# A change to a kernel

A Trainium2 kernel in raw Bass. Each change is traced through the code before it is run; then its result is given, and at the end why.

## The inputs

From the reference program:

~~~python
D_MODEL = 2048
BATCH = 1
SEQ = 256
DEPTH = 1
MEM_LEN = 256
MEM_HEADS = 4
MEM_HEAD_DIM = D_MODEL // MEM_HEADS
SC_W = D_MODEL // 4
SC_K = 3
RW_HEAD_DIM = 64
RW_W = D_MODEL // 4
RW_HEADS = RW_W // RW_HEAD_DIM
RW_LORA_W = 96
RW_LORA_A = 96
RW_LORA_G = 256
RW_DECAY_SCALE = math.exp(-0.5)
RW_LN_EPS = 64e-5
RET_HEADS = 4
RET_DK = 128
RET_DV = 2 * RET_DK
RET_CHUNK = 128
RET_LN_EPS = 1e-5
NSA_HEADS = 8
NSA_KV_HEADS = 2
NSA_DH = 64
NSA_GROUP = NSA_HEADS // NSA_KV_HEADS
CMP_LEN = 32
CMP_STRIDE = 16
CMP_HIDDEN = 256
SEL_BLOCK = 64
SEL_TOP = 16
WINDOW = 512
Q_BLOCK = 128
FFN_DIM = 5632
FFN_K = 3
ROPE_THETA = 10000.0
EPS = 1e-6
N_BRANCH = 4
SC_SIZES = (SC_W, SC_W, SC_W)
RW_SIZES = (RW_W, RW_W, RW_W, RW_LORA_W, RW_LORA_A, RW_LORA_G)
RET_SIZES = (RET_HEADS * RET_DK, RET_HEADS * RET_DK, RET_HEADS * RET_DV, RET_HEADS * RET_DV)
NSA_SIZES = (NSA_HEADS * NSA_DH,) + (NSA_KV_HEADS * NSA_DH,) * 6 + (NSA_HEADS * 3,)
GATE_SIZES = (D_MODEL,) * N_BRANCH
~~~

The reference program's inputs, by name, type and shape:

~~~text
x: float32 [1, 256, 2048]
mem: float32 [1, 256, 2048]
positions: int32 [1, 256]
ln_mix_pre: float32 [1, 2048]
ln_mix_post: float32 [1, 2048]
ln_mem_q: float32 [1, 2048]
ln_mem_kv: float32 [1, 2048]
ln_mem_post: float32 [1, 2048]
ln_ffn_pre: float32 [1, 2048]
ln_ffn_post: float32 [1, 2048]
w_in: float32 [1, 2048, 16088]
sc_conv: float32 [1, 3, 512]
rw_mu: float32 [1, 1984]
rw_w0: float32 [1, 512]
rw_w2: float32 [1, 96, 512]
rw_a0: float32 [1, 512]
rw_a2: float32 [1, 96, 512]
rw_g2: float32 [1, 256, 512]
rw_k_k: float32 [1, 512]
rw_k_a: float32 [1, 512]
rw_r_k: float32 [1, 8, 64]
rw_lnx_g: float32 [1, 512]
rw_lnx_b: float32 [1, 512]
nsa_cmp_pos: float32 [1, 2, 32, 64]
nsa_cmp_w1: float32 [1, 2, 2048, 256]
nsa_cmp_w2: float32 [1, 2, 256, 64]
w_branch: float32 [1, 2560, 2048]
w_out: float32 [1, 2048, 2048]
mem_wq: float32 [1, 2048, 2048]
mem_wkv: float32 [1, 2048, 4096]
mem_wo: float32 [1, 2048, 2048]
ffn_w_up: float32 [1, 2048, 11264]
ffn_conv_w: float32 [1, 3, 11264]
ffn_conv_b: float32 [1, 11264]
ffn_w_down: float32 [1, 5632, 2048]
~~~

## The kernel

This version passes the check below. Parts that the changes do not touch are left out, as marked.

~~~python
import math
from contextlib import ExitStack
import numpy as np
import concourse.bass as bass
from concourse import mybir
D = 2048
T = 256
P = 128
KT = D // P
MEM_HEADS, MEM_DH = 4, 512
RW_TILES, RW_CH = 4, 64
NCH = T // RW_CH
# ... lines 13 to 15 left out
NCMP = (T - 32) // 16 + 1
# ... lines 17 to 23 left out
def constant_columns():
    p = np.arange(P)
    i = np.arange(P)[None, :]
    cols = {}
    cols["ident"] = np.eye(P)
    rot = np.zeros((P, P))
    for m in range(P):
        rot[(m + 64) % P, m] = -1.0 if m < 64 else 1.0
    cols["rot128"] = rot
    rot = np.zeros((P, P))
# ... lines 34 to 36 left out
    cols["rot64"] = rot
    cols["ones64"] = (p[:, None] // 64 == i // 64).astype(float)
    cols["ones128"] = np.ones((P, P))
    for g in range(2):
        cols[f"dup{g}"] = (p[:, None] == 64 * g + i % 64).astype(float)
    s, t = (p % 64)[:, None], np.arange(64)[None, :]
    cols["strict"] = (s < t).astype(float)
    cols["incl"] = (s <= t).astype(float)
    for n in range(6):
        b = 1 << n
# ... lines 47 to 52 stand in the diff
    cols["cmp_neg"] = np.where(seen, 0.0, NEG)
    cols["cmp_seen"] = seen.astype(float)
    cols["inv_ret"] = (1.0 / 10000.0 ** np.linspace(0.0, 1.0, 64))[p % 64][:, None]
    cols["inv_nsa"] = (10000.0 ** (-np.arange(0, 64, 2) / 64.0))[p % 32][:, None]
    return cols
def decay_table():
    d = np.arange(T)[None, :] - np.arange(P)[:, None]
    out = []
    for h in range(RET_HEADS):
        lg = math.log(1.0 - 2.0 ** (-5.0 - h))
        dec = np.where(d >= 0, np.exp(np.maximum(d, 0) * lg), 0.0) * 128 ** -0.5
        out += [dec, dec[:, :P]]
    return np.concatenate(out, 1).astype(np.float32)
def build_constants():
    cols = constant_columns()
    at, out = {}, 0
    for k, v in cols.items():
        at[k] = (out, v.shape[1])
        out += v.shape[1]
    return np.concatenate([v for v in cols.values()], 1).astype(np.float32), at
# ... lines 73 to 76 left out
VEC_AT = {}
for _n, _c in VEC:
    VEC_AT[_n] = (sum(c for _, c in VEC[:len(VEC_AT)]), _c)
NVEC = sum(c for _, c in VEC)
GROUPS, GROUP_CHUNKS = 4, 21
MIX = ([("rw", i) for i in (4, 5, 6, 7, 0, 1, 2, 3, 8, 9, 10, 11)] + [("zw", 0), ("za", 0), ("rw", 12), ("rw", 13)]
       + [("sc", i) for i in range(12)] + [("kv", i) for i in range(6)] + [("cmp", i) for i in range(4)]
       + [("q", i) for i in range(4)]
       + [("rq", i) for i in range(4)] + [("rk", i) for i in range(4)] + [("rv", i) for i in range(8)]
       + [("rg", i) for i in range(8)])
M_GATES = len(MIX)
for _g in range(GROUPS):
    MIX += [("gate", 16 * _g + i) for i in range(16)] + [("br", 5 * _g + i) for i in range(5)]
NMIX = len(MIX)
# ... lines 91 to 97 stand in the diff
          (14, 16, P, ("rw", 13)))
SCALED = [("shift", 0), ("shift", 1), ("shift", 2), ("shift", 3), ("shift", 4), ("sc", 0), ("sc", 1), ("sc", 2), ("sc", 3),
          ("kv", 0), ("kv", 1), ("q", 0), ("rq", 0), ("rk", 0), ("rg", 0), ("rg", 1)]
SCALED = {key: n + 1 for n, key in enumerate(SCALED)}
def split_at(m, h):
    return 2 * m + h + 1 if m >= 2 else 2 * h + m + 1
M_WOUT = NMIX
# ... lines 105 to 119 left out
def program(nc, A, const_dram, decay_dram, const_at, out):
    f32, i32 = mybir.dt.float32, mybir.dt.int32
    ALU, ACT, AX = mybir.AluOpType, mybir.ActivationFunctionType, mybir.AxisListType
    MUL, ADD, SUB, MAX, MIN = ALU.mult, ALU.add, ALU.subtract, ALU.max, ALU.min
    ctx = ExitStack()
    with ctx:
        def sb(name, shape, dt=f32):
            return ctx.enter_context(nc.sbuf_tensor(name, shape, dt))
        sems = {}
        def sem(name):
            if name not in sems:
                sems[name] = ctx.enter_context(nc.semaphore(name))
            return sems[name]
# ... lines 133 to 145 left out
        def partr(a, *dims):
            return part(a, *dims, dt=mybir.dt.float32r)
        raw = part(0, 2, 2, 8, P)
        wsplit = [partr(8192, 2, 8, P), partr(10240, 2, 8, P), partr(4096, 2, 8, P), partr(6144, 2, 8, P)]
        H = partr(12288, KT, 2 * T)
        trig = part(20480, 2, 2, T)
        cross = part(21504, 2, T)
        gsig = part(22016, T)
        arena = part(22272, 27600)
        def cc(name):
            a, n = const_at[name]
            return cst[:, a:a + n]
        def vv(name, i=0, n=1, rows=P):
            a, _ = VEC_AT[name]
            return vec[0:rows, a + i:a + i + n]
        def slab(a, n, t=None):
            ap = arena[:, a:a + n]
            return ap if t is None else ap.rearrange("p (i t) -> p i t", t=t)
        bank = ctx.enter_context(nc.psum_tensor("bank", [P, 2, 512], f32))
        big = bank[:, :, 0:T]
        sm = ctx.enter_context(nc.psum_tensor("sm", [P, 6, 512], f32))
        A0 = 22272
        xT, sq0 = slab(8208, 4096, T), slab(12304, 4096, T)
        kmul = slab(17424, 1024).rearrange("p (a b t) -> p a b t", a=2, b=2)
        ones = slab(22288, 128)
        posf, posi = slab(23056, 256), part(A0 + 23312, T, dt=i32)
        zp = slab(0, 4112, 257)
        Z = slab(4112, 4096, T)
        sA = [slab(1024 * i, 1024) for i in range(4)]
        sB = [slab(8208 + 1024 * i, 1024) for i in range(4)]
        QR = slab(12304, 2048).rearrange("p (g two t) -> p g two t", two=2, t=64)
        sD = [slab(14352 + 1024 * i, 1024) for i in range(2)]
        sE = [slab(16400 + 1024 * i, 1024) for i in range(3)]
        scb = slab(19472, 1536).rearrange("p (b s t) -> p b s t", b=2, t=T)
        sct = slab(21008, 256)
        kvr = slab(21264, 1536, T)
        qn = slab(23056, 1024, T)
        kx = slab(24080, 2048).rearrange("p (b g h t) -> p b g h t", b=2, g=2, h=2)
        lora = slab(24080, 2048, 512)
        obr_sc = slab(26128, 1024, T)
        cw2k, cw2v = slab(27152, 256, P), slab(27408, 128, 64)
        vtok = slab(6160, 512).rearrange("p (b s c) -> p b s c", b=2, s=2)
# ... lines 188 to 194 stand in the diff
        sig, cs, dW = sA[0:3]
        aa = slab(21264, 1024)
        gl, kk, tmp, bonus = sB
        Bd, Cd = sD
        Zr, Zk, Zv, Zl = [slab(4112 + 1024 * i, 1024) for i in range(4)]
# ... lines 200 to 207 left out
        hidK = small[:, 80:140].rearrange("p (k c) -> p k c", k=2)
# ... lines 209 to 220 left out
        rv = slab(12304, 2048).rearrange("p (s c) -> p s c", s=2)
# ... lines 222 to 254 left out
        def y_done(quad, n):
            return (sem("half_used"), 2 * (M_DOWN + 11 * quad + 10) + 2) if n else (sem("y_mm"), quad + 1)
        block = ctx.enter_context(nc.Block())
        @block.sync
        def _(sp):
            def load_x(q):
                sp.dma_start(xT[:, 4 * q:4 * q + 4, :], A["xT"][:, 4 * q:4 * q + 4, :]).then_inc(sem(f"x_loaded{q}"), 16)
            hl, split = [sem(f"half_loaded{i}") for i in range(4)], sem("lo_done")
            def load(m, w, at):
                cols = w.shape[1]
# ... lines 265 to 299 left out
            for j in range(KT):
                load(M_WOUT + j, A["w_out"][j], one)
                if j == 1:
                    sp.wait_ge(sem("half_used"), 2 * (M_WOUT - 3) + 2)
                    sp.dma_start(memn, A["memT"]).then_inc(sem("mem_loaded"), 16)
                if j == 3:
                    sp.wait_ge(sem("half_used"), 2 * (M_WOUT - 3) + 2)
# ... lines 307 to 322 left out
        def _(pe):
            outd, half_used, lo_done = sem("chunk_out"), sem("half_used"), sem("lo_done")
            def columns_of(pair, s):
                return bank[:, s, :] if pair == 0 else sm[:, 2 * pair - 2 + s, :]
            def token_half(n, h, s, x, k0, dst, first, last):
                w = wsplit[(2 * n + h) % 4].rearrange("p l k c -> p l (k c)").rearrange("p l (k c) -> p l k c", c=4 * P)
                pe.wait_ge(lo_done, 2 * n + h + 1)
                for j in range(2):
                    k = k0 + 2 * h + j
                    xh, xl = x[:, k, s * P:(s + 1) * P], x[:, k, T + s * P:T + (s + 1) * P]
                    pe.matmul(dst, xh, w[:, 0, j, :], start=first and h == 0 and j == 0, stop=False,
                              skip_group_check=True)
                    pe.matmul(dst, xh, w[:, 1, j, :], start=False, stop=False, skip_group_check=True)
                    mm = pe.matmul(dst, xl, w[:, 0, j, :], start=False, stop=last and h == 1 and j == 1,
                                   skip_group_check=True)
                return mm
            def retention_values(n, step):
# ... lines 340 to 345 left out
                for h, s in order:
                    if c == 0 and h == 0:
                        pe.wait_ge(outd, first - 1 + 4 * quad + s)
                    mm = token_half(n, h, s, H, 4 * c, bank[:, s, :], c == 0, c == 3)
                    if s == 1:
                        mm.then_inc(half_used, 1)
                    elif c == 3 and h == 1:
                        mm.then_inc(sem("rv_first"), 1)
            def gate_half(n, h):
                g, i = divmod(MIX[n][1], 16)
                unit, c = divmod(i, 4)
                for s in range(2):
                    if c == 0 and h == 0:
                        if g == 0 and unit == 0:
                            pe.wait_ge(outd, M_GATES - 1 + s)
# ... lines 361 to 368 left out
                    mm = token_half(n, h, s, H, 4 * c, columns_of(unit, s), c == 0, c == 3)
                mm.then_inc(half_used, 1)
            def branch_half(n, h):
                g, b = divmod(MIX[n][1], 5)
# ... lines 373 to 379 left out
                mm.then_inc(half_used, 1)
            def merged_turned(g):
                pe.wait_ge(sem("merged"), g + 1)
                for k in range(4):
                    for s in range(2):
                        c = k % 2 * T + s * P
# ... lines 386 to 391 stand in the diff
                    retention_values(n, h)
                    return
                if what == "gate":
                    gate_half(n, h)
                    return
# ... lines 397 to 406 stand in the diff
                for term in ("high", "low") if h == 0 else ("low", "high"):
# ... lines 408 to 422 stand in the diff
                w = wsplit[2 * n + q // 2]
                for k in range(4 * q, 4 * q + 4):
                    pe.matmul(bank[:, n, :], w[:, 0, k % 8, :], H[:, k, :], start=k == 0, stop=False, skip_group_check=True)
            def first_low(n, h):
                pe.wait_ge(lo_done, split_at(n, h))
                for k in range(8 * h, 8 * h + 8):
                    mm = pe.matmul(bank[:, n, T:2 * T], wsplit[2 * n + h][:, 1, k % 8, :], H[:, k, 0:T], start=False,
                                   stop=h == 1 and k == 15, skip_group_check=True)
                return mm
            at_half = [4]
            def go(n, h=0):
                while at_half[0] < 2 * n + h:
                    mix_half(*divmod(at_half[0], 2))
                    at_half[0] += 1
            def sumsq(src, need, first, done, tiles=KT):
                for k in range(tiles):
# ... lines 439 to 564 left out
            def nsa_dup():
                pe.wait_ge(sem("scaled"), SCALED["kv", 0])
# ... lines 567 to 570 left out
                mm.then_inc(sem("nsa_dup_mm"), 1)
            def nsa_rot_k():
                pe.wait_ge(sem("scaled"), SCALED["kv", 1])
# ... lines 574 to 591 left out
            def nsa_cmp_out():
                pe.wait_ge(sem("nsa_hid"), 1)
# ... lines 594 to 604 left out
            def nsa_rot_kc():
                pe.wait_ge(sem("nsa_ready"), 2)
                pe.matmul(sm[:, 4, 64:94], cc("rot64"), kc0, start=True, stop=True).then_inc(sem("nsa_rope_mm"), 1)
# ... lines 608 to 647 left out
            def unit_pv(u):
# ... lines 649 to 656 left out
                for h in range(2):
# ... lines 658 to 660 left out
                    mm = pe.matmul(sm[r, 4 + q % 2, P:T], vtok[:, b, 1, 64 * g:64 * g + 64],
                                   pT[:, 512 + h * P:512 + (h + 1) * P], start=False, stop=False,
                                   skip_group_check=True)
                if b == 1:
                    mm = pe.matmul(sm[:, 4 + q % 2, 0:T], vcx[:, g, :], pcT[:, q, :], start=False, stop=True,
                                   skip_group_check=True)
# ... lines 667 to 695 left out
            for q in range(4):
# ... lines 697 to 699 left out
                if q == 1:
                    first_low(0, 0).then_inc(half_used, 1)
            first_low(0, 1).then_inc(half_used, 1)
            first_low(1, 0).then_inc(half_used, 1)
            first_low(1, 1).then_inc(half_used, 1)
# ... lines 705 to 769 left out
            rw_chunk_b(2)
            go(37, 1)
            rw_chunk_c(2)
            go(38)
# ... lines 774 to 779 stand in the diff
            nsa_cmp_out()
            go(40)
            rw_mean()
            go(40, 1)
# ... lines 784 to 825 left out
            def low_products(m, h, at, x, k0, n, dst, stop):
                pe.wait_ge(lo_done, at(2, 2 * m + h + 1))
# ... lines 828 to 832 left out
            def products(m, at, x0, k0, n0, x1, k1, n1, dst, start=True, stop=True, split=None):
# ... lines 834 to 836 left out
                low_products(m, 0, at, x0, k0, n0, dst, False).then_inc(half_used, 1)
# ... lines 838 to 840 left out
                high_products(m, 1, at, x1, k1, n1, dst, False, stop).then_inc(half_used, 1)
# ... lines 842 to 847 left out
            def quarter(m, q, x):
                w, o, b = wsplit[(2 * m + q // 2) % 4], q % 2 * 4, bank[:, m % 2, :]
                pe.wait_ge(lo_done, 2 * m + q // 2 + 1)
# ... lines 851 to 856 left out
            def two_chunks(m, x, ready, base, between):
                pe.wait_ge(prod_out, m - R_OFF - 1)
                pe.wait_ge(ready, base + 2)
                half(m, 0, x, start=True).then_inc(half_used, 1)
# ... lines 861 to 868 left out
                quarter(m, 3, x).then_inc(half_used, 1)
                quarter(m + 1, 3, x).then_inc(half_used, 2)
# ... lines 871 to 874 left out
            def y_norm(value):
                pe.wait_ge(sem("y_acc"), value)
                pe.matmul(sm[:, 5, 0:T], cc("ones128"), acc, start=True, stop=True).then_inc(sem("norm_mm"), 1)
# ... lines 878 to 890 left out
            def values_half(quad, c, h, s):
# ... lines 892 to 895 left out
                pe.wait_ge(lo_done, 2 * m + h + 1)
# ... lines 897 to 903 left out
                if s != V_FIRST:
                    mm.then_inc(half_used, 1)
# ... lines 906 to 958 left out
            pe.matmul(sm[:, 5, 0:T], cc("ones128"), sq[:, 1, :], start=False, stop=True).then_inc(sem("norm_mm"), 1)
            for q in range(4):
                pe.wait_ge(sem("stream_split"), 12 + q + 1)
                for c in range(2):
# ... lines 963 to 965 left out
                    if q % 2 == 0:
                        pe.wait_ge(lo_done, 2 * m + q // 2 + 1)
                    w = wsplit[(2 * m + q // 2) % 4]
                    for k in range(4 * q, 4 * q + 4):
                        pe.matmul(bank[:, m % 2, :], w[:, 0, k % 8, :], X1[:, k, :], start=k == 0, stop=False,
                                  skip_group_check=True)
# ... lines 972 to 974 left out
                    if q == 1 and c == 0:
                        mm.then_inc(half_used, 1)
                    elif q == 3:
                        mm.then_inc(half_used, 1 + c)
# ... lines 979 to 986 left out
            def down_half(quad, c, h, s):
# ... lines 988 to 999 left out
                pe.wait_ge(lo_done, 2 * m + h + 1)
# ... lines 1001 to 1006 left out
                if s != FIRST:
                    mm.then_inc(half_used, 1)
# ... lines 1009 to 1023 left out
        def _(act):
            outd = sem("chunk_out")
            act.sem_inc(sem("prod_out"), 2)
            act.dma_start(vec[:, :], A["vec"]).then_inc(sem("gains_loaded"), 16)
            cp, idt = ACT.Copy, ACT.Identity
# ... lines 1029 to 1035 left out
            half_loaded, half_used = [sem(f"half_loaded{i}") for i in range(4)], sem("half_used")
            one = lambda k, v: v
            def high(m, h, at, n=8):
                act.wait_ge(half_loaded[2 * (m % 2) + h], at(8, 16 * (m // 2 + 1)))
                if m >= 2:
                    act.wait_ge(half_used, at(2, 2 * m + h - 3))
                act.activation(wsplit[(2 * m + h) % 4][:, 0, 0:n, :], raw[:, m % 2, h, 0:n, :], cp)                    .then_inc(sem("hi_done"), 1)
            def x_high(q):
                act.wait_ge(sem(f"x_loaded{q}"), 16)
                for k in range(4 * q, 4 * q + 4):
                    act.activation(H[:, k, 0:T], xT[:, k, :], cp, scale=vv("ln_mix_pre", k)).then_inc(sem("hsplit_high"), 1)
# ... lines 1047 to 1053 left out
            x_high(3)
            for q in range(4):
                act.activation(sq0[:, 4 * q:4 * q + 4, :], xT[:, 4 * q:4 * q + 4, :], ACT.Square) \
                   .then_inc(sem("x_sq"), 1)
# ... lines 1058 to 1064 stand in the diff
                    g, unit = i // 16, i // 4 % 4
                    if g == 0 and unit == 3:
                        act.wait_ge(sem("obr_split"), 1)
                    elif unit == 0:
                        act.wait_ge(sem("merged"), g)
                    for s in range(2):
                        z = bank[:, s, :] if unit == 0 else sm[:, 2 * unit - 2 + s, :]
# ... lines 1072 to 1082 stand in the diff
                    k, z = divmod(at_half[0], 2)
                    at_half[0] += 1
                    if z == 0:
                        if k:
                            high(k + 1, 1, one)
                    else:
                        high(k + 2, 0, one)
                        mix_cross(k)
            def trig_sin():
                act.wait_ge(sem("trig_arg"), 1)
                act.activation(trig[:, :, :, :], trig[:, :, :, :], ACT.Sin).then_inc(sem("trig_ready"), 1)
            def rw_kk():
                act.wait_ge(sem("rw_mixed"), 1)
                for i in range(4):
                    mm = act.activation(s4(kk)[:, i, :], s4(Zk)[:, i, :], cp, scale=vv("rw_k_k", i))
# ... lines 1098 to 1125 left out
            def rw_gout():
                act.wait_ge(sem("rw_g_mm"), 1)
                act.activation(gl, sm[:, 0:2, :].rearrange("p b t -> p (b t)"), cp).then_inc(sem("rw_g_out"), 1)
            def wide(b, w=64):
                return sm[:, b:b + 2, :].rearrange("p b (g t) -> p (b g) t", t=w)
            def rw_v_out():
                act.wait_ge(sem("rw_s_mm"), 4)
                act.activation(g16(Vt), wide(2), cp).then_inc(sem("rw_v_out"), 1)
            def rw_c_out():
                act.wait_ge(sem("rw_s_mm"), 6)
                act.activation(g16(Ct), wide(2), cp).then_inc(sem("rw_s4_out"), 1)
# ... lines 1137 to 1139 left out
            def rw_rhs_out(c):
                act.wait_ge(sem("rw_rhs_mm"), c + 1)
                act.activation(q2(X0), quad(0, 0), cp).then_inc(sem("rw_rhs_out"), 1)
            def rw_y_out(c):
                act.wait_ge(sem("rw_y_mm"), c + 1)
                for b in range(2):
                    mm = act.activation(g16(Yc).rearrange("p (i c) t -> p i c t", c=4)[:, 2 * b:2 * b + 2, c, :],
                                        sm[:, b, 128:256].rearrange("p (j t) -> p j t", t=64), cp)
# ... lines 1148 to 1154 left out
            def nsa_kx():
                act.wait_ge(sem("zeroed"), 5)
                act.wait_ge(sem("nsa_dupk_mm"), 1)
                for h in range(2):
                    r = slice(64 * h, 64 * h + 64)
                    for b in range(2):
                        mm = act.activation(kx[r, b, :, h, :], sm[r, 4 + b, :].rearrange("p (g t) -> p g t", g=2), cp)
                mm.then_inc(sem("nsa_kx"), 1)
            def nsa_vt():
# ... lines 1164 to 1170 stand in the diff
                    mm = act.activation(vcx[r, :, 64 * h:64 * h + 64],
# ... lines 1172 to 1185 stand in the diff
            def nsa_pcT():
                act.wait_ge(sem("nsa_cmpT_mm"), 1)
                act.activation(pcT, sm[0:64, 4:6, :].rearrange("p b (q t) -> p (b q) t", t=T), cp) \
                   .then_inc(sem("nsa_pcT"), 1)
# ... lines 1190 to 1200 left out
            def unit_pT(u):
# ... lines 1202 to 1205 left out
                act.activation(pT[:, 512:768], sm[:, 3, 0:256], cp).then_inc(sem("nsa_pT"), 1)
                if u % 2 == 0 and u:
                    unit_o(u // 2 - 1)
            def unit_o(q):
                act.wait_ge(sem("nsa_pv_mm"), 2 * q + 2)
                act.activation(obr_nsa[:, q, :], sm[:, 4 + q % 2, 0:T], cp).then_inc(sem("nsa_o"), 1)
            def obr_high(src, n, x, name, need):
                act.wait_ge(sem(name), need)
                act.activation(X2[:, x:x + n, 0:T], src, cp).then_inc(sem("obr_high"), 1)
# ... lines 1215 to 1313 left out
            def cross_out(m, at, b):
                act.wait_ge(half_used, at(2, 2 * m + 2))
                act.activation(cross[:, b, :], bank[:, b, T:2 * T], cp).then_inc(sem("cross_out"), 1)
# ... lines 1317 to 1365 left out
            def turned(h):
                act.wait_ge(sem("ma_T_mm"), h + 1)
                act.activation(pmT[:, h % 2].rearrange("p s t -> p (s t)"), sm[:, 2, :], cp).then_inc(sem("ma_pT"), 1)
# ... lines 1369 to 1372 left out
            def values_out(quad, n):
# ... lines 1374 to 1376 left out
                else:
                    act.wait_ge(half_used, 2 * (M_MV + 4 * quad + 3) + 2)
# ... lines 1379 to 1402 left out
            def y_weighted(k):
                act.activation(yT[:, k, :], yT[:, k, :], cp, scale=vv("ln_mem_post", k)).then_inc(sem("y_weighted"), 1)
# ... lines 1405 to 1413 left out
            for q in range(4):
                act.wait_ge(sem("res_ready"), 4 + q + 1)
                for k in range(4 * q, 4 * q + 4):
                    act.activation(X1[:, k, 0:T], res[:, k, :], cp, scale=vv("ln_ffn_pre", k)).then_inc(sem("res_high"), 1)
                act.activation(msq[:, 4 * q:4 * q + 4, :], res[:, 4 * q:4 * q + 4, :], ACT.Square).then_inc(sem("res_sq"), 1)
            w2, b0 = VEC_AT["ffn_conv_w"][0] + 176, VEC_AT["ffn_conv_b"][0]
            def ffn_group(i, first, g, head):
                def inner_high(p):
                    act.wait_ge(sem("ffn_product"), i * PAIR_STEP + (2 * first + p + 1))
                    gt = slice(p, p + 1) if head else bass.ds(i * PAIR_STEP + p, 1)
                    act.activation(g[:, gt, 0:T], gtmp.unsqueeze(1), cp).then_inc(sem("g_high"), 1)
# ... lines 1425 to 1431 left out
                def gelu(p):
                    act.wait_ge(sem("ffn_tap"), at(2, 2 * (4 * first + 2 * p + 1)))
                    act.activation(ub[:, p % 2, 0, :], ub[:, p % 2, 0, :], ACT.Gelu_apprx_tanh).then_inc(sem("ffn_act"), 1)
# ... lines 1435 to 1474 left out
            def residual_scaled(n):
# ... lines 1476 to 1480 left out
                act.activation(x, x, cp, scale=root5c[:, s:s + 1]).then_inc(sem("res_T"), 1)
# ... lines 1482 to 1500 left out
        def _(pool):
# ... lines 1502 to 1508 left out
            pool.memset(kcx, 0.0).then_inc(sem("zeroed"), 1)
            pool.memset(zp[:, :, 0:1], 0.0).then_inc(sem("zeroed"), 1)
            pool.memset(seg, 1.0).then_inc(sem("zeroed"), 1)
            pool.wait_ge(sem("zeroed"), 3)
            pool.memset(g16(seg)[:, :, 0:1], 0.0).then_inc(sem("zeroed"), 1)
            def difference(m):
                a, b, rows, last = SHIFTS[m]
                pool.wait_ge(sem("scaled"), SCALED["shift", m])
                pool.tensor_tensor(Z[0:rows, a:b, :], zp[0:rows, a:b, 0:256], zp[0:rows, a:b, 1:257], SUB) \
# ... lines 1518 to 1525 left out
            link(pool.tensor_tensor(Bd, kk, aa, MUL))
            pool.wait_ge(sem("rw_exps"), 2)
            pool.tensor_tensor(Bd, Bd, cs, MUL)
            pool.wait_ge(sem("rw_cum"), 4)
# ... lines 1530 to 1535 stand in the diff
                pool.wait_ge(sem("scaled"), SCALED["sc", i])
                link(pool.tensor_tensor(c, c, x, MUL))
                link(pool.tensor_scalar(x, c, w[2], None, MUL))
                link(pool.tensor_scalar(t, c, w[1], None, MUL))
                link(pool.tensor_tensor(x[:, 1:], x[:, 1:], t[:, :T - 1], ADD))
                link(pool.tensor_scalar(t, c, w[0], None, MUL))
                link(pool.tensor_tensor(x[:, 2:], x[:, 2:], t[:, :T - 2], ADD))
                pool.tensor_tensor(obr_sc[:, i, :], x, b, MUL).then_inc(sem("sc_done"), 1)
# ... lines 1544 to 1549 stand in the diff
            pool.memset(vcx, 0.0).then_inc(sem("zeroed"), 1)
            pool.wait_ge(sem("nsa_hid"), 1)
            pool.tensor_copy(hidV[:, :, :, 1, :].rearrange("p k g c -> p (k g) c"),
                             hidV[:, :, :, 0, :].rearrange("p k g c -> p (k g) c")).then_inc(sem("nsa_hidV"), 1)
# ... lines 1554 to 1608 left out
        def _(dve):
# ... lines 1610 to 1621 left out
            def scaled_quarter(dst, src, q, name, done, n):
                for k in range(4 * q, 4 * q + 4):
                    mm = stt(dst[:, k, :], src[:, k, :], vv(name, k), rstd[:, :], MUL, MUL)
                mark(mm, done, n)
            one = lambda k, v: v
            def low(m, h, at, n=8):
                dve.wait_ge(sem("hi_done"), at(2, split_at(m, h)))
                w = wsplit[(2 * m + h) % 4]
                tt(w[:, 1, 0:n, :], raw[:, m % 2, h, 0:n, :], w[:, 0, 0:n, :].bitcast(f32), SUB).then_inc(sem("lo_done"), 1)
            def token_shift(m):
                a, b, rows, _ = SHIFTS[m]
                dve.wait_ge(sem("rw_diff"), m + 1)
                for i in range(a, b):
                    mm = stt(Z[0:rows, i, :], Z[0:rows, i, :], vv("rw_mu", i, rows=rows), zp[0:rows, i, 1:257], MUL, ADD)
# ... lines 1636 to 1642 stand in the diff
                        dve.wait_ge(sem("rw_y_mm"), NCH)
                    for s in range(2):
                        if s == 0:
                            dve.wait_ge(sem("rv_first"), i // 4 + 1)
                        else:
                            dve.wait_ge(sem("half_used"), 2 * n + 2)
                        ts(rv[:, s, i // 4 * 512:i // 4 * 512 + 512], bank[:, s, :], rcol[:, s:s + 1], None, MUL) \
                            .then_inc(sem("chunk_out"), 1 if s else 3)
                    return
                if what == "br":
                    branch_product(n)
                    return
                dve.wait_ge(sem("mix_cross"), CROSSED[n])
                rows, s, c = P, bank[:, n % 2, 0:T], cross[:, n % 2, :]
                if what == "rw":
                    d = zp[:, i if i < 12 else i + 2, 1:257]
                elif what == "zw":
                    d, rows = zp[:, 12, 1:257], 96
                elif what == "za":
                    d, rows = zp[:, 13, 1:257], 120
                elif what == "sc":
                    if i >= 6 and i % 3 == 0:
                        dve.wait_ge(sem("sc_done"), i // 3 - 1)
# ... lines 1666 to 1680 stand in the diff
                    d = rqk[:, i, :]
                elif what == "rk":
                    d = rqk[:, 4 + i, :]
                else:
# ... lines 1685 to 1687 left out
                tt(d[0:rows], s[0:rows], c[0:rows], ADD).then_inc(sem("chunk_out"), 1)
            def branch_product(n):
                g, b = divmod(MIX[n][1], 5)
                unit = BRANCH_OF[b]
                dve.wait_ge(sem("half_used"), 2 * n + 2)
                dve.wait_ge(sem("gate_out"), 8 * g + 2 * unit + 2)
                z = bank[:, :, :] if unit == 0 else sm[:, 2 * unit - 2:2 * unit, :]
# ... lines 1695 to 1698 left out
            def merged_low(g):
                dve.wait_ge(sem("stream_high"), g + 1)
                tt(X1[:, 4 * g:4 * g + 4, T:2 * T], sm[:, 4:6, :].rearrange("p b (k t) -> p (b k) t", t=T),
                   X1[:, 4 * g:4 * g + 4, 0:T].bitcast(f32), SUB).then_inc(sem("stream_split"), 1)
# ... lines 1703 to 1721 left out
            def scaled(key, last, x, n):
                dve.wait_ge(sem("chunk_out"), AT[last] + 1)
                tt(x, x, bc(rstd[0:x.shape[0], :], n), MUL).then_inc(sem("scaled"), 1)
            def scaled_shift(m):
                a, b, _, last = SHIFTS[m]
                if m == 3:
                    dve.wait_ge(sem("chunk_out"), AT[last] + 1)
# ... lines 1729 to 1809 left out
            dve.wait_ge(sem("zeroed"), 4)
# ... lines 1811 to 1869 left out
            def level2(n):
                dve.wait_ge(sem("rw_p2_mm"), 2 * n - 1)
                mm = tt(g16(Xm), g16(Xm), wide(2), SUB)
                if n < 5:
                    dve.wait_ge(sem("rw_p2_mm"), 2 * n)
                    mm = tt(g16(Zm), g16(Zm), wide(0), SUB)
                mark(mm, "rw_x_ready", n + 1)
            def nsa_blocks(kv):
                dve.wait_ge(sem("nsa_dup_mm"), 1)
                src = sm[:, 4 + kv, :].rearrange("p (g c l o) -> p g c l o", g=2, l=8, o=2)
                for o in range(2):
                    r = slice(64 * o, 64 * o + 64)
                    for hi in range(2):
                        for g in range(2):
                            pos = vv("cmp_pos", 16 * kv + 8 * hi, 8)[r]
                            mm = tt(blk[r, kv, 8 * hi:8 * hi + 8, g, :],
                                    src[r, g, hi:hi + NCMP, :, o].rearrange("p c l -> p l c"),
                                    bl(pos, NCMP), ADD)
# ... lines 1888 to 1895 stand in the diff
            q2 = lambda a: a.rearrange("p (b t) -> p b t", b=2)
            wc = WC.rearrange("p (i c) -> p i c", c=4)
            def state(c):
                dve.wait_ge(sem("rw_ds_mm"), c + 1)
# ... lines 1900 to 2123 left out
            def ma_low(h):
                s = slice(4 * h, 4 * h + 4)
                dve.wait_ge(sem("ma_o_high"), h + 1)
                tt(X2[:, s, T:2 * T], sm[:, 3:5, :].rearrange("p b (k t) -> p (b k) t", t=T),
                   X2[:, s, 0:T].bitcast(f32), SUB).then_inc(sem("ma_o"), 1)
            def add_cross(dst, number, b):
                dve.wait_ge(sem("cross_out"), number)
                tt(dst, bank[:, b:b + 1, 0:T], cross[:, b:b + 1, :], ADD).then_inc(sem("prod_out"), 1)
            def crossed(m):
                return m - R_OFF - 1 - (KT if m >= M_WQ else 0)
            def low_quarter(dst, src, q, need, first, done):
                s = slice(4 * q, 4 * q + 4)
                dve.wait_ge(sem(need), first + q)
                tt(dst[:, s, T:2 * T], src[:, s, :], dst[:, s, 0:T].bitcast(f32), SUB).then_inc(sem(done), 1)
# ... lines 2138 to 2286 left out
            def residual_turned(n):
                b, t = divmod(n, 4)
                dst = resT[32 * t:32 * t + 32].rearrange("p s (k b c) -> p b s k c", b=4, c=32)[:, b]
                src = res[32 * b:32 * b + 32].rearrange("p k (s t c) -> p t s k c", s=2, c=32)[:, t]
                dve.transpose(dst, src).then_inc(sem("res_turned"), 1)
# ... lines 2292 to 2329 left out
def tiles(w, m=P):
    k = w.shape[0] // P
    return w.reshape(k, P, w.shape[1] // m, m).transpose(2, 1, 0, 3).reshape(w.shape[1] // m, P, k * m)
# ... lines 2333 to 2337 left out
def layout(x):
    z = lambda n: np.zeros(n, np.float32)
# ... lines 2340 to 2342 left out
    a["xT"] = x["x"][0].T.reshape(KT, P, T).transpose(1, 0, 2)
    a["memT"] = x["mem"][0].T.reshape(KT, P, T).transpose(1, 0, 2)
    a["positions"] = x["positions"]
    a["w_rw"] = np.concatenate([tiles(w_in[:, RW:RW + 1536]), tiles(w_in[:, RW + 1728:RW + 1984])])
    za = np.concatenate([w_in[:, RW + 1632:RW + 1728], w_in[:, NSA + 1280:NSA + 1304], np.zeros((D, 8), np.float32)], 1)
    a["w_zwa"] = np.concatenate([tiles(w_in[:, RW + 1536:RW + 1664]), tiles(za)])
    sc = tiles(w_in[:, :1536])
    a["w_sc"] = sc.reshape(3, 4, P, -1).transpose(1, 0, 2, 3).reshape(12, P, -1)
    a["w_nq"] = tiles(w_in[:, NSA:NSA + 512])
    a["w_kv"] = tiles(w_in[:, NSA + 512:NSA + 1280])
    a["w_rq"] = tiles(w_in[:, RET:RET + 512])
    a["w_rk"] = tiles(w_in[:, RET + 512:RET + 1024])
    a["w_rv"] = wide(w_in[:, RET + 1024:RET + 2048])
    a["w_rg"] = tiles(w_in[:, RET + 2048:RET + 3072])
# ... lines 2357 to 2363 stand in the diff
    a["lora_g"] = x["rw_g2"][0].reshape(2, P, 512).transpose(1, 0, 2)
    a["w_out"], a["w_q"], a["w_o"] = [tiles(x[k][0]) for k in ("w_out", "mem_wq", "mem_wo")]
    a["w_mk"] = tiles(x["mem_wkv"][0][:, :D])
    a["w_mv"] = wide(x["mem_wkv"][0][:, D:])
    up = tiles(x["ffn_w_up"][0])
    a["w_up"] = up.reshape(2, FT, P, -1).transpose(1, 0, 2, 3).reshape(2 * FT, P, -1)
# ... lines 2370 to 2375 left out
    parts["rw_mu"] = columns(np.concatenate([mu[:1632], z(32), mu[1632:1728], z(32), mu[1728:]]))
    parts["cmp_pos"] = x["nsa_cmp_pos"][0].reshape(2, 16, P).transpose(2, 0, 1).reshape(P, 32)
    pair = lambda v: v.reshape(-1, 2, FT, P).transpose(3, 0, 2, 1).reshape(P, -1)
# ... lines 2379 to 2397 left out
~~~

## The check

Each version is built for the chip and then run in the instruction-level simulator with its race detector on. The run must end, and the outputs must be finite and agree with the reference within bounds. A version can fail by a data race, a semaphore race, a deadlock, NaN or inf, wrong values, a read of memory that it has not written, or a refusal by the build. The simulator fills memory that was never written with NaN and refuses most reads of bytes that still belong to an earlier tile.

## Change 1, to the kernel above

~~~diff
--- before.py
+++ after.py
@@ -47,6 +47,7 @@
         cols[f"up{n}"] = ((s // (2 * b) == t // (2 * b)) & (s // b % 2 == 0) & (t // b % 2 == 1)).astype(float)
     cols["low0"] = ((s // 2 == t // 2) & (s % 2 == 1) & (t % 2 == 0)).astype(float)
     cols["eye64"] = (s == t).astype(float)
+    cols["add30"] = ((p[:, None] % 30 == np.arange(30)[None, :]) & (p[:, None] < 60)).astype(float)
     cols["causal"] = np.where(i <= p[:, None], 0.0, NEG)
     c = np.arange(NCMP)[None, :]
     seen = np.concatenate([(16 * c + 31 <= 128 * k + p[:, None]) for k in range(2)], 1)
@@ -91,7 +92,7 @@
 AT = {}
 for _n, _c in enumerate(MIX):
     AT[_c] = _n
-CROSSED = [sum(what not in ("rv", "gate", "br") for what, _ in MIX[:n + 1]) for n in range(NMIX)]
+CROSSED = [sum(what not in ("rv", "gate", "br", "cmp") for what, _ in MIX[:n + 1]) for n in range(NMIX)]
 BRANCH_OF = (0, 1, 2, 2, 3)
 BRANCH_X = (8, 12, 0, 4, 16)
 SHIFTS = ((4, 8, P, ("rw", 7)), (0, 4, P, ("rw", 3)), (8, 12, P, ("rw", 11)), (12, 14, 96, ("za", 0)),
@@ -188,7 +189,10 @@
         hidV = slab(6672, 256).rearrange("p (k g h c) -> p k g h c", k=2, g=2, h=2)
         vcx = slab(6928, 256, P)[0:64]
         blk = slab(18448, 960).rearrange("p (k i g c) -> p k i g c", k=2, i=16, g=2)
-        blk2 = partr(A0 + 15376, 2, 3072)
+        blk2 = [partr(A0 + 19472, 1028), partr(A0 + 23040, 1028)]
+        blk_parts = [b[:, 0:960].rearrange("p (i l c) -> p i l c", i=16, l=2) for b in blk2]
+        blk_sum = blk.rearrange("p k i g c -> p k i (g c)")
+        hidY = [slab(20504, 512), slab(18448, 512)]
         decay = slab(16400, 1536, 384)
         s4 = lambda a: a.rearrange("p (i t) -> p i t", t=T)
         g16 = lambda a: a.rearrange("p (g t) -> p g t", t=64)
@@ -386,6 +390,28 @@
                         mm = pe.transpose(sm[:, 4 + k // 2, c:c + P], merged[:, s, (4 * g + k) * P:(4 * g + k + 1) * P],
                                           cc("ident"))
                 mm.then_inc(sem("merged_T"), 1)
+            def compressed(n, h):
+                kv, c = divmod(MIX[n][1], 2)
+                w = wsplit[(2 * n + h) % 4].rearrange("p l k c -> p l (k c)").rearrange("p l (k c) -> p l k c", c=2 * P)
+                if c == 0 and h == 0:
+                    pe.wait_ge(outd, AT["cmp", 0] - 1 + kv)
+                    pe.wait_ge(sem("zeroed"), 7)
+                    pe.wait_ge(sem("blk_low"), kv + 1)
+                pe.wait_ge(lo_done, 2 * n + h + 1)
+                for j in range(4):
+                    k = 8 * c + 4 * h + j
+                    mm = pe.matmul(bank[:, (AT["cmp", 0] + kv) % 2, :], blk2[kv][:, 60 * k:60 * k + P], w[:, :, j, :],
+                                   start=k == 0, stop=k == 15, skip_group_check=True)
+                mm.then_inc(half_used, 1)
+            def compressed_sums():
+                for kv in range(2):
+                    pe.wait_ge(outd, AT["cmp", 0] + 3 + kv)
+                    for t in range(2):
+                        for l in range(2):
+                            mm = pe.matmul(sm[:, 5, 256 + 60 * kv + 30 * t:286 + 60 * kv + 30 * t],
+                                           hidY[kv][:, 256 * l + P * t:256 * l + P * t + P], cc("add30"),
+                                           start=l == 0, stop=l == 1)
+                mm.then_inc(sem("nsa_dup_mm"), 1)
             def mix_half(n, h):
                 what = MIX[n][0]
                 if what == "rv":
@@ -397,10 +423,11 @@
                 if what == "br":
                     branch_half(n, h)
                     return
+                if what == "cmp":
+                    compressed(n, h)
+                    return
                 if h == 0 and n >= 2:
                     pe.wait_ge(outd, n - 1)
-                if h == 0 and what == "cmp":
-                    pe.wait_ge(sem("blk_low"), MIX[n][1] // 2 + 1)
                 b = bank[:, n % 2, :]
                 w = wsplit[(2 * n + h) % 4]
                 pe.wait_ge(sem("hi_done"), 2 * n + h + 1)
@@ -408,15 +435,12 @@
                     if term == "low":
                         pe.wait_ge(lo_done, 2 * n + h + 1)
                     for k in range(8):
-                        c = (MIX[n][1] // 2 * 16 + 8 * h + k) * 30
                         if term == "high":
-                            dst, x = (b[:, 0:60], blk2[:, :, c:c + 30]) if what == "cmp" else (b, H[:, 8 * h + k, :])
-                            mm = pe.matmul(dst, w[:, 0, k, :], x, start=h == 0 and k == 0, stop=h == 1 and k == 7,
+                            mm = pe.matmul(b, w[:, 0, k, :], H[:, 8 * h + k, :], start=h == 0 and k == 0,
+                                           stop=h == 1 and k == 7, skip_group_check=True)
+                        else:
+                            mm = pe.matmul(b[:, T:2 * T], w[:, 1, k, :], H[:, 8 * h + k, 0:T], start=False, stop=False,
                                            skip_group_check=True)
-                        else:
-                            dst, x = (b[:, 30:60], blk2[:, 0, c:c + 30]) if what == "cmp" \
-                                else (b[:, T:2 * T], H[:, 8 * h + k, 0:T])
-                            mm = pe.matmul(dst, w[:, 1, k, :], x, start=False, stop=False, skip_group_check=True)
                 mm.then_inc(half_used, 1)
             def first_high(n, q):
                 pe.wait_ge(sem("hi_done"), split_at(n, q // 2))
@@ -774,6 +798,7 @@
             rw_chunk_a(3)
             go(38, 1)
             rw_chunk_b(3)
+            compressed_sums()
             go(39)
             rw_chunk_c(3)
             go(39, 1)
@@ -1058,7 +1083,7 @@
             act.dma_start(cst[:, :], const_dram).then_inc(sem("consts_loaded"), 16)
             def mix_cross(n):
                 what, i = MIX[n]
-                if what in ("rv", "br") or what == "gate" and i % 4 < 3:
+                if what in ("rv", "br", "cmp") or what == "gate" and i % 4 < 3:
                     return
                 act.wait_ge(half_used, 2 * n + 2)
                 if what == "gate":
@@ -1072,11 +1097,7 @@
                         act.activation(gts[:, unit, s, :], z, ACT.Sigmoid, scale=rcol[:, s:s + 1]) \
                            .then_inc(sem("gate_out"), 1)
                     return
-                if what == "cmp":
-                    s, d = bank[:, n % 2, 30:60], cross[:, n % 2, 0:30]
-                else:
-                    s, d = bank[:, n % 2, T:2 * T], cross[:, n % 2, :]
-                act.activation(d, s, cp).then_inc(sem("mix_cross"), 1)
+                act.activation(cross[:, n % 2, :], bank[:, n % 2, T:2 * T], cp).then_inc(sem("mix_cross"), 1)
             at_half = [0]
             def go(n, h=0):
                 while at_half[0] < 2 * n + h:
@@ -1164,7 +1185,7 @@
                 act.wait_ge(sem("nsa_vtok_mm"), 1)
                 act.activation(vtok.rearrange("p b s c -> p (b s c)"), sm[:, 4, :], cp).then_inc(sem("nsa_vtok"), 1)
             def nsa_vcx():
-                act.wait_ge(sem("zeroed"), 7)
+                act.wait_ge(sem("zeroed"), 9)
                 act.wait_ge(sem("nsa_cmp_mm"), 2)
                 for h in range(2):
                     r = slice(32 * h, 32 * h + 32)
@@ -1172,14 +1193,18 @@
                                         sm[r, 5, 0:128].rearrange("p (g t) -> p g t", g=2), cp)
                 mm.then_inc(sem("nsa_vcx"), 1)
             def nsa_hid():
-                act.wait_ge(outd, AT[("cmp", 3)] + 1)
-                act.activation(hidK, hidK, ACT.Gelu_apprx_tanh)
-                v = hidV[:, :, :, 0, 0:NCMP]
-                act.activation(v, v, ACT.Gelu_apprx_tanh).then_inc(sem("nsa_hid"), 1)
+                act.wait_ge(sem("zeroed"), 9)
+                act.wait_ge(sem("nsa_dup_mm"), 2)
+                act.activation(hidK.rearrange("p k c -> p (k c)"), sm[:, 5, 256:316], ACT.Gelu_apprx_tanh)
+                for k in range(2):
+                    mm = act.activation(hidV[:, k, :, 0, 0:NCMP],
+                                        sm[:, 5, 316 + 30 * k:346 + 30 * k].rearrange("p (g c) -> p g c", g=2),
+                                        ACT.Gelu_apprx_tanh)
+                mm.then_inc(sem("nsa_hid"), 1)
             def blk_high(kv):
                 act.wait_ge(sem("nsa_blk"), kv + 1)
-                act.activation(blk2[:, 0, 480 * kv:480 * kv + 480], blk[:, kv].rearrange("p i g c -> p (i g c)"), cp) \
-                   .then_inc(sem("blk_high"), 1)
+                act.wait_ge(sem("sc_done"), 4)
+                act.activation(blk_parts[kv][:, :, 0, :], blk_sum[:, kv], cp).then_inc(sem("blk_high"), 1)
             def nsa_cmp_exp():
                 act.wait_ge(sem("nsa_cmp_arg"), 1)
                 act.activation(esc, esc, ACT.Exp, scale=NSA_SCALE).then_inc(sem("nsa_cmp_e"), 1)
@@ -1530,6 +1555,8 @@
             pool.tensor_tensor(Cd, Zk, cs, MUL).then_inc(sem("rw_bc"), 1)
             pool.wait_ge(sem("rw_g_mm"), 1)
             pool.memset(kx, 0.0).then_inc(sem("zeroed"), 1)
+            pool.wait_ge(sem("trig_arg"), 1)
+            pool.memset(blk2[1][:, 960:1028], 0.0).then_inc(sem("zeroed"), 1)
             def short_conv(i):
                 b, c, x, t = [scb[:, i % 2, s, :] for s in range(3)] + [sct]
                 w = [vv("sc_conv", 4 * j + i) for j in range(3)]
@@ -1544,6 +1571,7 @@
             for i in range(4):
                 short_conv(i)
             pool.wait_ge(sem("sc_done"), 4)
+            pool.memset(blk2[0][:, 960:1028], 0.0).then_inc(sem("zeroed"), 1)
             pool.sem_inc(sem("branches"), 1)
             pool.wait_ge(sem("rw_s_mm"), 4)
             pool.memset(slab(6672, 256), 0.0).then_inc(sem("zeroed"), 1)
@@ -1636,7 +1664,15 @@
                 mm.then_inc(sem("rw_mixed"), 1)
             def evict(n):
                 what, i = MIX[n]
-                if what == "gate" or what == "rv" and i % 4 < 3 or what == "br" and i % 5 == 2:
+                if what == "gate" or what == "rv" and i % 4 < 3 or what == "br" and i % 5 == 2 \
+                        or what == "cmp" and i % 2 == 0:
+                    return
+                if what == "cmp":
+                    kv = i // 2
+                    dve.wait_ge(sem("half_used"), 2 * n + 2)
+                    dve.wait_ge(sem("sc_done"), 4)
+                    dve.tensor_copy(hidY[kv], bank[:, (AT["cmp", 0] + kv) % 2, :])\
+                        .then_inc(sem("chunk_out"), 1 if kv else 3)
                     return
                 if what == "rv":
                     if i == 3:
@@ -1666,15 +1702,6 @@
                     d = scb[:, i // 3 % 2, i % 3, :]
                 elif what == "kv":
                     d = kvr[:, i, :]
-                elif what == "cmp":
-                    kv, ht = divmod(i, 2)
-                    if kv:
-                        dve.wait_ge(sem("zeroed"), 7)
-                    s, c = bank[:, n % 2, 0:30], cross[:, n % 2, 0:30]
-                    d = hidK[:, ht, :]
-                    if kv:
-                        s, c = [v.rearrange("p (g c) -> p g c", g=2) for v in (s, c)]
-                        d = hidV[:, ht, :, 0, 0:NCMP]
                 elif what == "q":
                     d = qn[:, i, :]
                 elif what == "rq":
@@ -1888,8 +1915,7 @@
                 mm.then_inc(sem("nsa_blk"), 1)
             def blk_low(kv):
                 dve.wait_ge(sem("blk_high"), kv + 1)
-                tt(blk2[:, 1, 480 * kv:480 * kv + 480], blk[:, kv].rearrange("p i g c -> p (i g c)"),
-                   blk2[:, 0, 480 * kv:480 * kv + 480].bitcast(f32), SUB).then_inc(sem("blk_low"), 1)
+                tt(blk_parts[kv][:, :, 1, :], blk_sum[:, kv], blk_parts[kv][:, :, 0, :].bitcast(f32), SUB).then_inc(sem("blk_low"), 1)
             def u_out(c):
                 dve.wait_ge(sem("rw_u_mm"), c + 1)
                 dve.tensor_copy(q2(U), sm[:, 2:4, 0:128]).then_inc(sem("rw_u_out"), 1)
@@ -2357,7 +2383,7 @@
     gates = np.stack([wide(w_in[:, GATE + j * D:GATE + (j + 1) * D]) for j in range(4)])
     a["w_gate"] = gates.reshape(4, 4, 4, P, 16 * P).transpose(1, 0, 2, 3, 4).reshape(64, P, 16 * P)
     a["w_br"] = wide(x["w_branch"][0])
-    a["w_cmp1"] = np.concatenate([tiles(x["nsa_cmp_w1"][0, k]) for k in range(2)])
+    a["w_cmp1"] = x["nsa_cmp_w1"][0].reshape(4, 8, P, 2 * P).transpose(0, 2, 1, 3).reshape(4, P, 16 * P)
     w2 = x["nsa_cmp_w2"][0].reshape(2, 2, P, 64).transpose(2, 0, 1, 3)
     a["w_cmp2"] = np.concatenate([np.concatenate([w2, w2], -1)[:, 0].reshape(P, 2 * P), w2[:, 1].reshape(P, P)], 1)
     a["lora_wa"] = np.stack([x["rw_w2"][0], x["rw_a2"][0]], 1)
~~~

### Trace

1. Hunks in order.
- `add30`: a [128, 30] constant, 30 more columns in `cst`.
- `CROSSED` stops counting "cmp".
- `blk2` becomes two 1028-wide float32r pieces at arena 19472 and 23040. `blk_parts`, `blk_sum` and `hidY` (arena 20504 and 18448) are new.
- PE: `compressed` and `compressed_sums`; the cmp paths in `mix_half` go. One call lands after `rw_chunk_b(3)`.
- ACT: `mix_cross` skips cmp; `nsa_vcx`, `nsa_hid` and `blk_high` change waits, and `nsa_hid` its sources.
- Pool: two more memsets that increment `zeroed`, and a wait on `trig_arg`.
- DVE: `evict` for cmp copies a whole bank to `hidY`; `blk_low` writes the new layout.
- Host: `w_cmp1` is laid out again.

2. Algebra. `blk_parts` splits 960 columns as (16, 2, 30): for tile k, columns 60k..60k+29 are high and 60k+30..60k+59 low. The stationary operand is `blk2[kv][:, 60 * k:60 * k + P]`; k=0 reads 0..127, k=7 reads 420..547, k=15 reads 900..1027, the last column of 1028. The moving operand `w[:, :, j, :]` is [128, 2, 256], so 512 columns: one full bank, the limit for one matmul.
Rows 0..29 hold high x times (w high | w low), and rows 30..59 hold low x times both. Rows 60..127 are leftovers of other tiles. `add30` picks p%30 for p<60, and l=0,1 are accumulated, so all four products are summed. The leftovers meet zero weights; they must still be finite. For k<14 they are other parts of `blk_parts`; k=14 reads 840..967 and k=15 reads to 1027, both reaching the zeroed 960:1028.

3. Weights. `reshape(4, 8, P, 2 * P).transpose(0, 2, 1, 3)` on (2, 2048, 256) gives chunk i = 2·kv+c with eight k tiles of 256 columns. A half holds 1024 columns, four tiles; j in half h is tile 8c+4h+j, which is `k = 8 * c + 4 * h + j`. The shape stays (4, 128, 2048). This matches.

4. `chunk_out`. The MIX indices are rw and z 0..15, sc 16..27, kv 28..33, cmp 34..37, q 38..41. After evict(33) the count is 34. evict(34) returns; evict(35) adds 3 (37); evict(36) returns; evict(37) adds 1 (38). The total is four, as before.
- n=34 waits 33: evict(32) has freed bank 0.
- n=36 waits 34: evict(33) has freed bank 1.
- n=38 waits n-1 = 37: the copy out of bank 0 is done.
- n=39 waits 38: bank 1 is done.
- `compressed_sums` waits 37, then 38, so each `hidY` is written before PE reads it.
The kv=0 copy may run while PE fills bank 1; the banks differ, so the PSUM collision rule of the Trainium skill's PSUM page is kept.

5. Weight splits. The `hi_done` wait disappears for cmp. `pe.wait_ge(lo_done, 2 * n + h + 1)` covers it, since `low` waits `hi_done` at the same number. Every half still increments `half_used` once, so later arithmetic such as `2 * n + 2` stands. `CROSSED` and `mix_cross` both omit cmp, so the count for n=38 agrees.

6. `zeroed`. Pool order: kcx 1, zp 2, seg 3, seg stripes 4, kx 5, blk2[1] tail 6, blk2[0] tail 7, hidV 8, vcx 9. Waits: `nsa_kx` 5, `compressed` 7, `nsa_vcx` 9, `nsa_hid` 9. All match; the old hidV wait on DVE went away with the DVE write, and ACT now has its own.

7. Does blk2[0] collide with short-convolution data? It covers 19472..20499 inside `scb` (19472..21007). `blk_high` waits `sc_done` 4, after Pool's last reader; the tail memset follows Pool's own wait on 4. `hidY[0]` covers 20504..21015 and reaches 8 words into `sct`; the DVE copy also waits `sc_done` 4. The overlaps are ordered.

8. Does blk2[1], 23040..24067, collide with `posf`, `posi` or `qn`? Pool waits `trig_arg` before the short convolutions, so `sc_done` 4 implies the angle has been formed before `blk_high(1)` writes there. `qn` starts at 23056 and is first written by evict(38), which depends on `half_used` for n=38, behind the PE reads of n=36 and 37; matmuls complete in program order. `kx` starts at 24080 and is clear of it. Whatever else lies in 22800..23055 is left out.

9. `hidY[1]`, 18448..18959, lies over `blk`. Its readers are `blk_high` and `blk_low`. PE n=36 waits `blk_low` 2, which itself waits `blk_high` 2; evict(37) waits `half_used` after those. All reads of `blk` precede the overwrite. Previously the low part went to 15376+3072 = 18448, on `blk` itself; the new layout no longer overwrites it there.

10. New deadlocks? `blk_high` waits `sc_done` 4. evict(25) (sc i=9) already waits `sc_done` 2, so Pool has passed the rw waits by then, and `SCALED` puts sc 3 before the kv keys that feed `nsa_blk`. Pool can therefore reach 4.
The `trig_arg` wait closes a cycle only if DVE forms the angle after evict(22), which waits `sc_done` 1. DVE's order there is left out; `posf` is named among the opening buffers beside `xT`, but that does not settle it.

11. `nsa_hid` now waits `nsa_dup_mm` 2, which PE gives after `rw_chunk_b(3)`; formerly it waited for `chunk_out` 38, available after `go(38)`. If ACT called `nsa_hid` before an output that `rw_chunk_a(3)` or `rw_chunk_b(3)` needs, PE and ACT would wait on each other. ACT's call order is left out. PE's own consumer, `nsa_cmp_out`, follows the sums and still waits `nsa_hid` 1. No printed line forms the cycle.

12. sm bank 5, columns 256..375. The `nsa_dup` output there is read by `nsa_blocks` before `blk_low`, hence before the sums. `nsa_cmp_out` writes bank 5 only after `nsa_hid`, whose last activation carries the increment on a strict-FIFO engine. Printed rw users stay in sm 0..3. `nsa_kx` also reads bank 5, on ACT; its place relative to the sums is left out. Each `start=l == 0` clears bits, not data, and finished sums receive no later addition.

13. ACT reads 256:316 as (t, 30) into `hidK`'s 60 columns, and 316+30k as (g, 15) into `hidV`; column order (g c) follows `blk_sum`. `nsa_dup_mm` has both increments on PE in program order, and `nsa_blocks` needs only 1. Operands: Pool memsets touch SBUF only, and the [128, 30] fp32 sums fit one bank. The memset on a float32r view is new in the print; the Trainium skill does not say that it is refused. The 30 constant columns add 120 bytes; the total cannot be formed.

14. Weighing: values, counts and overlaps all close. The riskiest new access is the reuse of 19472..21015 and 23040..24067, closed by `act.wait_ge(sem("sc_done"), 4)` together with Pool's `trig_arg` wait. What remains is the unseen ACT and DVE call order, where a deadlock would be the likeliest failure. The forecast is a pass.

Verdict before the run: it passes the check (chance of passing: 77 in 100).

### Result

The version was refused by the build.

~~~text
AssertionError: memset: ap has dtype dt.float32r, which MEMSET cannot write (the compiler back end fails NEFF generation with NCC_IXCG864, an ISA check); memset a float32 bitcast of the access pattern instead, ap.bitcast(dt.float32), which fills it with the constant's float32 bits (a float32r matmul truncates the low 12 mantissa bits of whatever the tile holds)
  line 2420, in kernel: program(nc, A, A["constants"], A["decay"], const_at, out)
  line 1525, in program: @block.gpsimd
  line 1559, in _: pool.memset(blk2[1][:, 960:1028], 0.0).then_inc(sem("zeroed"), 1)
~~~

## Trying a fix

The build stops at line 1559, `pool.memset(blk2[1][:, 960:1028], 0.0)`: the access pattern is float32r, which MEMSET cannot write. The change set this off, since it makes `blk2` two pieces from `partr(A0 + 19472, 1028)` and `partr(A0 + 23040, 1028)`, and `partr` passes `dt=mybir.dt.float32r`. Step 13 noticed the float32r memset but took it as allowed. The same slip stands in the memset of `blk2[0][:, 960:1028]`, which the build had not reached. Both tails must still be written with finite values, because `compressed` reads them as stationary columns for k=14 and k=15. A repair can give each memset a float32 view of the same bytes. The bitcast belongs at the two memsets, since the matmuls and the writes of `blk_parts` need the float32r type. Zero has the same bits in either type.

~~~diff
--- before.py
+++ after.py
@@ -1557,5 +1557,5 @@
             pool.memset(kx, 0.0).then_inc(sem("zeroed"), 1)
             pool.wait_ge(sem("trig_arg"), 1)
-            pool.memset(blk2[1][:, 960:1028], 0.0).then_inc(sem("zeroed"), 1)
+            pool.memset(blk2[1][:, 960:1028].bitcast(f32), 0.0).then_inc(sem("zeroed"), 1)
             def short_conv(i):
                 b, c, x, t = [scb[:, i % 2, s, :] for s in range(3)] + [sct]
@@ -1572,5 +1572,5 @@
                 short_conv(i)
             pool.wait_ge(sem("sc_done"), 4)
-            pool.memset(blk2[0][:, 960:1028], 0.0).then_inc(sem("zeroed"), 1)
+            pool.memset(blk2[0][:, 960:1028].bitcast(f32), 0.0).then_inc(sem("zeroed"), 1)
             pool.sem_inc(sem("branches"), 1)
             pool.wait_ge(sem("rw_s_mm"), 4)
~~~

Both memsets now write float32 zeros to the same 68 columns, so this refusal goes, and no count, wait or address changes. `.bitcast(f32)` on a sliced float32r view is already used in `low`. The risk is a second fault that the build stop hid: the order of calls on ACT and DVE is left out, and a matmul might refuse a stationary operand whose zero tail was written as plain float32. The arithmetic and the overlaps of the trace close, so a pass is likelier. Chance of passing: 77 in 100.

The patched version passed the check.

The pass confirms that both tail memsets build as float32 fills and that the whole change then passes in the simulator; the patched version was not run on a chip. The patch cures the fault: the same bytes are zeroed, with no wait added and no part of the change given up. The run does not bear out either risk that the forecast named. No other printed memset goes through a float32r view defined in the print.

## Why change 1 failed

The deciding rule is one of operand dtype and comes from the build's message: a memset may not write through a float32r view, whatever the order, counts or overlaps. Before the change `blk2` was already a float32r buffer, but the printed code filled it through ACT's `activation` and DVE's `tt`, and it had no padding columns to clear. The memset is what the change added.

On a chip. The build refuses this version, so no program exists and nothing reaches a chip.

The trace in hindsight. Step 13 is the false step. It noted "The memset on a float32r view is new in the print" and then let it pass because it had found no rule against it. The printed code offered a warning sign: `zp`, `kx`, `vcx` and `slab(6672, 256)`, which other printed memsets fill, go through `slab`, not `partr`, and where DVE reads a high part written through a float32r view the printed code uses `.bitcast(f32)`. That shows the dtype deserved a question, though not by itself the refusal, since ACT and DVE write float32r views without a bitcast.

Step 14 ranked a deadlock as the likeliest failure and left this operand out, so its forecast of a pass was false. The counts of `chunk_out` and `zeroed` in steps 4 and 6 and the overlap checks in steps 7 to 9 are not contradicted: the patched version, which differs only by the two bitcasts, passed. The same pass shows that the call orders which steps 10 and 11 left open form no deadlock.

To carry over. When a change adds a memset on a buffer, trace the view back to its declared dtype: a memset through a float32r view is refused by this builder, while a memset through a float32 view of the same bytes, such as `.bitcast(f32)` gives, is accepted.
